# A change to a kernel

A Trainium2 kernel in Tile. Each change is traced through the code before it is run; then its result is given, and at the end why.

## The inputs

From the reference program:

~~~python
D_MODEL = 1024
BATCH = 1
SEQ = 256
DEPTH = 2
ATTN_WIDTH = D_MODEL // 2
HEAD_DIM = 64
ATTN_HEADS = ATTN_WIDTH // HEAD_DIM
DILATED_PAIRS = ((128, 1), (512, 4), (2048, 16))
SSM_WIDTH = D_MODEL - ATTN_WIDTH
SSM_GROUP_CH = 16
SSM_GROUPS = SSM_WIDTH // SSM_GROUP_CH
SSM_STATE = 64
IN_WIDTH = 3 * ATTN_WIDTH + SSM_WIDTH
MOE_GROUPS = 4
EXPERTS_PER_GROUP = 4
N_EXPERTS = MOE_GROUPS * EXPERTS_PER_GROUP
EXPERT_FF = D_MODEL // 4
TOP_K_INNER = 2
RMS_EPS = 1e-6
DT_MIN = 1e-3
DT_MAX = 1e-1
kernel_name = "hymba_s5_dilated_hmoe_trunk"
_drawn_inputs = setup_inputs
def setup_inputs(seed: int = 0) -> dict:
    key = jax.random.key(seed)
    ks = jax.random.split(key, 24)
    nrm = jax.random.normal
    L, D = DEPTH, D_MODEL
    G, P, H = SSM_GROUPS, SSM_STATE, SSM_GROUP_CH
    return {
        "x": nrm(ks[0], (BATCH, SEQ, D), jnp.float32),
        "ln1_g": 1.0 + 0.02 * nrm(ks[1], (L, D), jnp.float32),
        "w_in": nrm(ks[2], (L, D, IN_WIDTH), jnp.float32) * D ** -0.5,
        "lam_re": -0.5 + 0.01 * nrm(ks[3], (L, G, P), jnp.float32),
        "lam_im": jnp.pi * jnp.arange(P, dtype=jnp.float32) + 0.01 * nrm(ks[4], (L, G, P), jnp.float32),
        "log_dt": jax.random.uniform(ks[5], (L, G), jnp.float32, math.log(DT_MIN), math.log(DT_MAX)),
        "b_re": nrm(ks[6], (L, G, P, H), jnp.float32) * (2 * H) ** -0.5,
        "b_im": nrm(ks[7], (L, G, P, H), jnp.float32) * (2 * H) ** -0.5,
        "c_re": nrm(ks[8], (L, G, H, P), jnp.float32) * (2 * P) ** -0.5,
        "c_im": nrm(ks[9], (L, G, H, P), jnp.float32) * (2 * P) ** -0.5,
        "d_skip": nrm(ks[10], (L, G, H), jnp.float32),
        "w_glu": nrm(ks[11], (L, SSM_WIDTH, SSM_WIDTH), jnp.float32) * SSM_WIDTH ** -0.5,
        "gn_attn": 1.0 + 0.02 * nrm(ks[12], (L, ATTN_WIDTH), jnp.float32),
        "gn_ssm": 1.0 + 0.02 * nrm(ks[13], (L, SSM_WIDTH), jnp.float32),
        "w_out": nrm(ks[14], (L, ATTN_WIDTH + SSM_WIDTH, D), jnp.float32) * (ATTN_WIDTH + SSM_WIDTH) ** -0.5,
        "ln2_g": 1.0 + 0.02 * nrm(ks[15], (L, D), jnp.float32),
        "w_router_grp": nrm(ks[16], (L, D, MOE_GROUPS), jnp.float32) * D ** -0.5,
        "b_router_grp": 0.01 * nrm(ks[17], (L, MOE_GROUPS), jnp.float32),
        "w_router_exp": nrm(ks[18], (L, MOE_GROUPS, D, EXPERTS_PER_GROUP), jnp.float32) * D ** -0.5,
        "b_router_exp": 0.01 * nrm(ks[19], (L, MOE_GROUPS, EXPERTS_PER_GROUP), jnp.float32),
        "w_gate": nrm(ks[20], (L, N_EXPERTS, D, EXPERT_FF), jnp.float32) * D ** -0.5,
        "w_up": nrm(ks[21], (L, N_EXPERTS, D, EXPERT_FF), jnp.float32) * D ** -0.5,
        "w_down": nrm(ks[22], (L, N_EXPERTS, EXPERT_FF, D), jnp.float32) * EXPERT_FF ** -0.5,
        "final_g": 1.0 + 0.02 * nrm(ks[23], (D,), jnp.float32),
    }
def setup_inputs(seed=0):
    import zlib
    import numpy as np
    out = dict(_drawn_inputs(seed))
    spreads = {}
    factors = {'lam_re': 64.0,
     'gn_ssm': 2.937,
     'b_router_grp': 23.377,
     'b_router_exp': 18.991,
     'final_g': 8.486,
     'b_im': 2.693,
     'gn_attn': 5.647,
     'ln2_g': 4.114}
    for name, (base, spread) in spreads.items():
        noise = np.random.default_rng([zlib.crc32(name.encode()), seed]).standard_normal(out[name].shape)
        drawn = base * np.exp(spread * noise) if base else spread * noise
        out[name] = __import__('jax').numpy.asarray(drawn.astype(out[name].dtype))
    for name, factor in factors.items():
        out[name] = (out[name] * factor).astype(out[name].dtype)
    return out
~~~

## The kernel

This version passes the check below. Parts that the changes do not touch are left out, as marked.

~~~python
import math
from contextlib import ExitStack
from collections import deque
from itertools import chain
import numpy as np
import concourse.bass as bass
import concourse.tile as tile
from concourse import mybir
from concourse._compat import with_exitstack
F32 = mybir.dt.float32
F32R = mybir.dt.float32r
I32 = mybir.dt.int32
BF16 = mybir.dt.bfloat16
AF = mybir.ActivationFunctionType
ALU = mybir.AluOpType
AX = mybir.AxisListType
PSUM = bass.MemoryType.PSUM
NL = 2
S = 256
D = 1024
EPS = 1e-6
NEG = -1.0e30
MAGIC = 12582912.0
TWO_PI = 2.0 * math.pi
C1 = 6.28125
C2 = TWO_PI - C1
PI_LO = 3.1415925
GELU_C = math.sqrt(2.0 / math.pi)
_SMALL = [
# ... lines 30 to 34 left out
_OFF = {}
# ... lines 36 to 39 left out
N_SMALL = _n
N_FIRST = _OFF["mgs"][0]
EXPERT_UNITS = ["e0a", "e0b"] + [f"e{e + (p != 'd')}{p}" for e in range(15) for p in ("a", "b", "d")] + ["e15d"]
MIX_UNITS = ["oa0", "oa1", "glu", "os0", "os1"]
LAYER_UNITS = [["v0", "v1", "k0", "q0", "u0", "u1", "k1", "q1"] + MIX_UNITS + EXPERT_UNITS,
               ["u0", "u1", "v0", "v1", "k0", "q0", "k1", "q1"] + MIX_UNITS + EXPERT_UNITS]
NU = len(LAYER_UNITS[0])
RAW = 5
HL = 4
@with_exitstack
def trunk(ctx: ExitStack, tc: tile.TileContext, x_d, big_d, small_d, bc_d, fg_d, out_d):
    nc = tc.nc
    ctx.enter_context(tc.manual_schedule())
    V, A, G, PE = nc.vector, nc.scalar, nc.gpsimd, nc.tensor
    sb = ctx.enter_context(tc.tile_pool(name="sb", bufs=1))
    ps = ctx.enter_context(tc.tile_pool(name="ps", bufs=1, space=PSUM))
    def T(shape, tag, dt=F32, bufs=1):
        return sb.tile(shape, dt, tag=tag, name=tag, bufs=bufs)
    def PA():
        return ps.tile([128, 512], F32, tag="pa", name="pa", bufs=2)
    def PS():
        return ps.tile([128, 512], F32, tag="ps", name="ps", bufs=2)
    def PN(tag, bufs=1):
        return ps.tile([128, 512], F32, tag=tag, name=tag, bufs=bufs)
    def quad():
        return [[PN("sc", 2), PN("sc", 2)], [PN("po"), PN("sa")]]
    side = deque()
    def step(n=1):
        for _ in range(n):
            if side:
                side.popleft()()
    def drain():
        while side:
            side.popleft()()
    units = [(l, n) for l in range(NL) for n in LAYER_UNITS[l]]
    uidx = {k: i for i, k in enumerate(units)}
    halves = [(l, n, i) for (l, n) in units for i in range(2)]
    hidx = {k: i for i, k in enumerate(halves)}
    raw = {}
    hl = {}
    cur = {"load": 0, "split": 0}
    def load_to(n):
        while cur["load"] < min(n, len(halves)):
            l, nm, i = halves[cur["load"]]
            t = T([128, 1024], "raw", bufs=RAW)
            nc.sync.dma_start(t, big_d[uidx[(l, nm)], :, i * 1024:(i + 1) * 1024])
            raw[(l, nm, i)] = t
            cur["load"] += 1
    def split_to(n):
        while cur["split"] < min(n, len(halves)):
            l, nm, i = halves[cur["split"]]
            cur["split"] += 1
            load_to(cur["split"])
            if nm != "glu":
                src = raw[(l, nm, i)]
                hi = T([128, 1024], "hi", F32R, bufs=HL)
                A.activation(hi, src, AF.Copy)
                lo = T([128, 1024], "lo", F32R, bufs=HL)
                (G if on_pool(l, cur["split"], nm) else V).tensor_tensor(lo, src, hi, op=ALU.subtract)
                hl[(l, nm, i)] = (hi, lo)
            load_to(cur["split"] + RAW)
    def on_pool(l, n, nm):
        if nm[0] == "e":
            return n % (5 if l + 1 < NL else 4) == 0
        return n <= 2 if l == 0 else n % 2 == 0
    def half(l, nm, i):
        n = hidx[(l, nm, i)] + HL
        if nm[0] != "e":
            n = min(n, hidx[(l, "os1", 1)] + 1)
        split_to(n)
        return hl.pop((l, nm, i))
    def mm3(out, lh, ll, rh, rl, first, last):
        PE.matmul(out, lh, rh, start=first, stop=False)
        PE.matmul(out, lh, rl, start=False, stop=False)
        PE.matmul(out, ll, rh, start=False, stop=last)
    sm = T([128, N_SMALL], "small")
    def C(name, l=None, per=None):
        o, w = _OFF[name]
        if l is not None:
            return sm[:, o + l * per:o + (l + 1) * per]
        return sm[:, o:o + w]
# ... lines 121 to 124 left out
    load_to(2)
    bc0 = [T([128, 2, 16, 16], "bc", bufs=2) for _ in range(2)]
    nc.sync.dma_start(bc0[0], bc_d[0, :, 0:2])
    load_to(4)
    nc.sync.dma_start(sm[:, N_FIRST:], small_d[:, N_FIRST:])
    load_to(RAW)
    nc.sync.dma_start(bc0[1], bc_d[0, :, 2:4])
    ident = C("ident")
    ones = C("ones")
    iota = C("iota")
    smask = C("smask")
    mgs = C("mgs")
    tri16 = T([128, 128], "tri16", BF16)
    ones16 = T([128, 128], "ones16", BF16)
# ... lines 139 to 141 left out
    pw = T([128, 2, 5, W32], "pw")
# ... lines 143 to 149 left out
    lam = sm[:, 0:2 * W32].rearrange("p (c w) -> p c w", c=2)
    def cmul_steps(eng, orr, oi, ar, ai, br, bi, tmp):
        yield eng.tensor_tensor(orr, ar, br, op=ALU.mult)
        yield eng.tensor_tensor(tmp, ai, bi, op=ALU.mult)
        yield eng.tensor_tensor(orr, orr, tmp, op=ALU.subtract)
        yield eng.tensor_tensor(oi, ar, bi, op=ALU.mult)
        yield eng.tensor_tensor(tmp, ai, br, op=ALU.mult)
        yield eng.tensor_tensor(oi, oi, tmp, op=ALU.add)
    def run(it):
        for _ in it:
            pass
    def parameters():
        spare = Ei.rearrange("p a c -> p (a c)")
        used = [0]
        def tmp(n):
            o = used[0]
            used[0] += n * W32
            return spare[:, o:o + n * W32]
        def tmp2(n=1):
            return tmp(2 * n).rearrange("p (c w) -> p c w", c=2)
        pq = [tmp2(4).rearrange("p c (n w) -> p c n w", n=4) for _ in range(2)]
        def vmul(o, a, b):
            V.tensor_tensor(o, a, b, op=ALU.mult)
        def both(v, n):
            return v.unsqueeze(1).to_broadcast([128, 2, n, W32])
        def cmul(o, a, b, n):
            p, q = (v[:, :, 0:n] for v in pq)
            br, bi = (b[:, c] if n == b.shape[2] else b[:, c].to_broadcast([128, n, W32]) for c in range(2))
            vmul(p, a, both(br, n))
            vmul(q, a, both(bi, n))
            V.tensor_tensor(o[:, 0], p[:, 0], q[:, 1], op=ALU.subtract)
            V.tensor_tensor(o[:, 1], q[:, 0], p[:, 1], op=ALU.add)
        yield
        dt = tmp(1)
        A.activation(dt, C("ldt"), AF.Exp)
# ... lines 185 to 189 left out
        V.tensor_scalar(t1, th, 1.0 / TWO_PI, MAGIC, op0=ALU.mult, op1=ALU.add)
        V.tensor_scalar(t1, t1, -MAGIC, None, op0=ALU.add)
        V.scalar_tensor_tensor(th, in0=t1, scalar=-C1, in1=th, op0=ALU.mult, op1=ALU.add)
        V.scalar_tensor_tensor(th, in0=t1, scalar=-C2, in1=th, op0=ALU.mult, op1=ALU.add)
        V.tensor_scalar(th, th, PI_LO, -PI_LO, op0=ALU.min, op1=ALU.max)
        V.scalar_tensor_tensor(t1, in0=th, scalar=-1.0, in1=th, op0=ALU.mult, op1=ALU.max)
        yield
        A.activation(uu[:, 1, 0], th, AF.Sin)
        A.activation(uu[:, 0, 0], t1, AF.Sin, bias=C("halfpi"), scale=-1.0)
        G.memset(pw[:, 0, 0], 1.0)
        G.memset(pw[:, 1, 0], 0.0)
        l2 = tmp2()
        vmul(l2, lam, lam)
        inv = tmp(1)
        V.tensor_tensor(inv, l2[:, 0], l2[:, 1], op=ALU.add)
        V.reciprocal(inv, inv)
        vmul(l2, lam, inv.unsqueeze(1).to_broadcast([128, 2, W32]))
        yield
        vmul(rad, mag, mag)
        vmul(rad, rad, rad)
        vmul(pw[:, :, 1], uu[:, :, 0], mag.unsqueeze(1).to_broadcast([128, 2, W32]))
        nr = tmp2()
        V.tensor_scalar(nr[:, 0], pw[:, 0, 1], -1.0, None, op0=ALU.add)
        A.activation(nr[:, 1], pw[:, 1, 1], AF.Copy)
        A.activation(rev[:, :, 3], pw[:, :, 1], AF.Copy)
        cmul(pw[:, :, 2:3], pw[:, :, 1:2], pw[:, :, 1:2], 1)
        A.activation(rev[:, :, 2], pw[:, :, 2], AF.Copy)
        cmul(pw[:, :, 3:5], pw[:, :, 1:3], pw[:, :, 2:3], 2)
        for k in (3, 4):
            A.activation(rev[:, :, 4 - k], pw[:, :, k], AF.Copy)
        p, q = tmp2(), tmp2()
        vmul(p, nr, l2[:, 0:1].to_broadcast([128, 2, W32]))
        vmul(q, nr, l2[:, 1:2].to_broadcast([128, 2, W32]))
        V.tensor_tensor(co[:, 0], p[:, 0], q[:, 1], op=ALU.add)
        V.tensor_tensor(co[:, 1], p[:, 1], q[:, 0], op=ALU.subtract)
        cmul(lw, rev, co.unsqueeze(2), 4)
        cmul(uu[:, :, 1:2], uu[:, :, 0:1], uu[:, :, 0:1], 1)
        cmul(uu[:, :, 2:3], uu[:, :, 1:2], uu[:, :, 1:2], 1)
    def router_weights():
        G.tensor_copy(tri16, C("tri"))
        G.memset(ones16, 1.0)
        for l in range(NL):
            wv = C("wr", l, 160).rearrange("p (k e) -> p k e", k=8)
            G.tensor_tensor(wrs[:, l], wv, C("ln2", l, 8).unsqueeze(2).to_broadcast([128, 8, 20]), op=ALU.mult)
    CL = [T([128, 16, 128], f"CL{c}") for c in "ri"]
    Er = T([128, 16, 64], "Er")
    Ei = T([128, 16, 64], "Ei")
    Rt = T([128, 16, 64], "Rt")
    G.memset(Rt[:, :, 0:1], 0.0)
    built = {}
    bb = T([128, 2, 16, 16], "bb")
    def compact(eng, l, dr, di, src, tr, ti, hf):
        tm = T([128, 8, 4, 16], "bld_t")
        a = slice(8 * hf, 8 * hf + 8)
        t = slice(16 * l + 8 * hf, 16 * l + 8 * hf + 8)
        sr, si = (src[:, c, a].unsqueeze(2).to_broadcast([128, 8, 4, 16]) for c in range(2))
        lr, li = (v[:, :, t].rearrange("p j a -> p a j").unsqueeze(3).to_broadcast([128, 8, 4, 16]) for v in (tr, ti))
        yield from cmul_steps(eng, dr, di, sr, si, lr, li, tm)
    def load_bc(l, i):
        bt = T([128, 2, 16, 16], "bc", bufs=2)
        nc.scalar.dma_start(bt, bc_d[l, :, 2 * i:2 * i + 2])
        return bt
    def steps_w(l, eng, bt):
        l16 = slice(16 * l, 16 * l + 16)
        bw = built["w"] = T([128, 2, 16, 4, 16], "bw")
        for hf in range(2):
            a = slice(8 * hf, 8 * hf + 8)
            yield from compact(eng, l, bw[:, 0, a], bw[:, 1, a], bt, lw[:, 0], lw[:, 1], hf)
        tb = T([128, 16, 16], "bld_t")
        kr, ki = (v[:, l16].unsqueeze(2).to_broadcast([128, 16, 16]) for v in (co[:, 0], co[:, 1]))
        yield from cmul_steps(eng, bb[:, 0], bb[:, 1], bt[:, 0], bt[:, 1], kr, ki, tb)
    def steps_e(l, eng, tag):
        l16 = slice(16 * l, 16 * l + 16)
        yield V.tensor_copy(Rt[:, :, 1:64], rad[:, l16].unsqueeze(2).to_broadcast([128, 16, 63]))
        eng.tensor_copy(Er[:, :, 0:1], uu[:, 0, 2, l16].unsqueeze(2))
        yield eng.tensor_copy(Ei[:, :, 0:1], uu[:, 1, 2, l16].unsqueeze(2))
        n = 1
        et = T([128, 16, 32], tag)
        while n < 64:
            fr = Er[:, :, n - 1:n].to_broadcast([128, 16, n])
            fi = Ei[:, :, n - 1:n].to_broadcast([128, 16, n])
            it = cmul_steps(eng, Er[:, :, n:2 * n], Ei[:, :, n:2 * n], Er[:, :, 0:n], Ei[:, :, 0:n], fr, fi, et[:, :, 0:n])
            if n < 16:
                run(it)
                yield
            else:
                yield from it
            n *= 2
    def steps_c(l, eng, lag, ct):
        for hf in range(2):
            a = slice(8 * hf, 8 * hf + 8)
            cc = [T([128, 8, 4, 16], f"bld_{c}") for c in "ri"]
            yield from compact(eng, l, cc[0], cc[1], ct, pw[:, 0, 0:4], pw[:, 1, 0:4], hf)
            for _ in range(lag):
                yield
            for c in range(2):
                dst = CL[c].rearrange("p a (j g h) -> p a j g h", j=4, g=2)
                for gs in range(2):
                    m = mgs[:, 2 * c + gs:2 * c + gs + 1]
                    yield A.activation(dst[:, a, :, gs, :], cc[c], AF.Copy, scale=m)
    def tasks_w():
        bw = built["w"]
        Wt = [T([128, 16, 128], f"W{c}") for c in "ri"]
        nats = {}
        def nat(b, c):
            n = T([128, 4, 4, 2, 16], "nat", bufs=2)
            for gs in range(2):
                A.activation(n[:, :, :, gs, :], bw[:, c, 4 * b:4 * b + 4], AF.Copy, scale=mgs[:, gs:gs + 1])
            nats[b, c] = n
        def turn(b, c):
            n = nats.pop((b, c))
            p = PS()
            for q in range(4):
                PE.transpose(p[:, q * 128:(q + 1) * 128], n[:, q].rearrange("p j g h -> p (j g h)"), ident)
            V.tensor_copy(Wt[c][:, 4 * b:4 * b + 4, :].rearrange("p a b -> p (a b)"), p)
        order = [(b, c) for b in range(4) for c in range(2)]
        tasks = [lambda: nat(*order[0])]
        for i in range(8):
            def f(i=i):
                if i < 7:
                    nat(*order[i + 1])
                turn(*order[i])
            tasks.append(f)
        return Wt, tasks
    def tasks_t():
        Tt = T([128, 16, 128], "Wr")
        bm = [T([128, 16, 2, 16], "nat", bufs=2) for _ in range(2)]
        G.memset(Tt, 0.0)
        for c in range(2):
            for gs in range(2):
                A.activation(bm[c][:, :, gs, :], bb[:, c], AF.Copy, scale=mgs[:, gs:gs + 1])
        def f(b):
            p = PS()
            for q in range(4):
                pr = 4 * b + q
                for c in range(2):
                    PE.matmul(p[0:32, q * 128:(q + 1) * 128], bm[c][:, pr].rearrange("p g h -> p (g h)"),
                              CL[c][:, pr, :], start=(c == 0), stop=(c == 1))
            pv = p.rearrange("p (q n) -> p q n", q=4)
            for j in range(4):
                dst = Tt[32 * j:32 * j + 32, 4 * b:4 * b + 4, 32 * j:128]
                src = pv[0:32, :, 0:128 - 32 * j]
                if j % 2 == 0:
                    A.activation(dst, src, AF.Copy)
                else:
                    V.tensor_copy(dst, src)
        return Tt, [lambda b=b: f(b) for b in range(4)]
    def rms_scale(ms, n, mult, width, tag):
        r = T([128, width], tag, bufs=2)
        G.tensor_scalar(r, ms, mult / n, EPS, op0=ALU.mult, op1=ALU.add)
        G.tensor_tensor(r, r, mhalf[:, 0:width], op=ALU.pow)
        return r
    def squares(ms, i, t):
        junk = T([128, 1024], "b1")
        A.activation(junk, x[:, t, :], AF.Square, accum_out=ms[:, i:i + 1])
    def layer(l):
# ... lines 346 to 348 left out
        U = big[:, 3072:4096].rearrange("p (a c) -> p a c", a=16)
        U4 = big[:, 3072:4096].rearrange("p (m a c) -> p m a c", m=4, a=4)
        hn = big[:, 4096:6144].rearrange("p (t d) -> p t d", t=2)
        ZZ = big[:, 4096:6144].rearrange("p (h z a c) -> p h z a c", h=2, z=2, a=8)
        tA, tB = (big[:, o:o + 1024].rearrange("p (a c) -> p a c", a=16) for o in (6144, 7168))
        if l == 0:
            par = parameters()
            next(par)
        for t in range(2):
            ms1 = T([128, 1], f"ms1{t}")
            squares(ms1, 0, t)
            if l == 0 and t == 1:
                next(par)
            rs1 = rms_scale(ms1, D, 1.0, 1, f"rs1{t}")
            V.tensor_scalar(hn[:, t, :], x[:, t, :], rs1, None, op0=ALU.mult)
        hh = T([128, 8, S], "b1", F32R)
        hlo = T([128, 8, S], "b2", F32R)
# ... lines 366 to 371 left out
                PE.transpose(o, hn[:, t, k * 128:(k + 1) * 128], ident)
        for k in range(8):
            o = tp[k // 2][:, (k % 2) * 256:(k % 2) * 256 + 256]
            A.activation(hh[:, k, :], o, AF.Copy, scale=ln1[:, k:k + 1])
            V.scalar_tensor_tensor(hlo[:, k, :], in0=o, scalar=ln1[:, k:k + 1], in1=hh[:, k, :],
                                   op0=ALU.mult, op1=ALU.subtract)
        if l == 0:
            run(par)
            router_weights()
            run(steps_w(0, G, bc0[0]))
            run(steps_e(0, G, "bld_r"))
            sc_ = steps_c(0, G, 0, bc0[1])
        def proj_t(nm, pull):
            p = PA()
            for i in range(2):
                wh, wl = half(l, nm, i)
                for kk in range(4):
                    k = 4 * i + kk
                    for m in range(2):
                        c = slice(kk * 256 + m * 128, kk * 256 + m * 128 + 128)
                        o = p[:, m * 256:(m + 1) * 256]
                        PE.matmul(o, wh[:, c], hh[:, k, :], start=(k == 0 and m == 0), stop=False, skip_group_check=True)
                        PE.matmul(o, wh[:, c], hlo[:, k, :], start=False, stop=False, skip_group_check=True)
                        PE.matmul(o, wl[:, c], hh[:, k, :], start=False, stop=(k == 7), skip_group_check=True)
                    step(pull(k))
            return p
        def project_u(i, pull):
            p = proj_t(f"u{i}", pull).rearrange("p (m c j) -> p m c j", m=2, j=4)
            for pl in range(4):
                for j in range(4):
                    dst = U4[32 * j:32 * j + 32, 2 * i:2 * i + 2, pl, :]
                    src = p[32 * pl:32 * pl + 32, :, :, j]
                    if (4 * pl + j) % 3 == 0:
                        A.activation(dst, src, AF.Copy)
                    else:
                        V.tensor_copy(dst, src)
        SS = T([128, 2, 16, 64], "b7")
        Sr, Si = SS[:, 0], SS[:, 1]
        def clear():
            G.memset(Sr[:, :, 0:1], 0.0)
            G.memset(Si[:, :, 0:1], 0.0)
        def states(hf):
            hs = slice(8 * hf, 8 * hf + 8)
            vv = []
            def vmat():
                for c in range(2):
                    vv.append(PS())
                    for q in range(8):
                        pr = 8 * hf + q
                        PE.matmul(vv[c][:, q * 64:(q + 1) * 64], Wt[c][:, pr, :], U[:, pr, :], start=True, stop=True)
            zr, zi = ZZ[:, hf, 0], ZZ[:, hf, 1]
            a, b = tA[:, hs], tB[:, hs]
            er, ei = Er[:, hs], Ei[:, hs]
            s0, s1 = slice(0, 63), slice(1, 64)
            def fl(ap):
                return ap.rearrange("p a c -> p (a c)")
            def v3(c):
                return vv[c].rearrange("p (a c) -> p a c", a=8)
            def tt(o, i0, i1, op):
                V.tensor_tensor(o, i0, i1, op=op)
            def scan(o, i):
                V.tensor_tensor_scan(fl(o), fl(Rt[:, hs]), fl(i), 0.0, op0=ALU.mult, op1=ALU.add)
            return [
                vmat,
                lambda: (tt(zr, v3(0), er, ALU.mult), tt(a, v3(1), ei, ALU.mult)),
                lambda: (tt(zi, v3(1), er, ALU.mult), tt(b, v3(0), ei, ALU.mult)),
                lambda: (tt(zr, zr, a, ALU.add), tt(zi, zi, b, ALU.subtract)),
                lambda: (scan(a, zr), scan(b, zi)),
                lambda: (tt(Sr[:, hs, s1], a[:, :, s0], er[:, :, s0], ALU.mult),
                         tt(zr[:, :, s0], b[:, :, s0], ei[:, :, s0], ALU.mult)),
                lambda: (tt(Si[:, hs, s1], b[:, :, s0], er[:, :, s0], ALU.mult),
                         tt(zi[:, :, s0], a[:, :, s0], ei[:, :, s0], ALU.mult)),
                lambda: (tt(Sr[:, hs, s1], Sr[:, hs, s1], zr[:, :, s0], ALU.subtract),
                         tt(Si[:, hs, s1], Si[:, hs, s1], zi[:, :, s0], ALU.add)),
            ]
        def project_v(pull):
            pv = [PN("sc", 2) for _ in range(2)]
            for n in range(2):
                for i in range(2):
                    wh, wl = half(l, f"v{n}", i)
                    for kk in range(2):
                        k = 4 * n + 2 * i + kk
                        c = slice(kk * 512, kk * 512 + 512)
                        for t in range(2):
                            ts = slice(t * 128, t * 128 + 128)
                            mm3(pv[t], hh[:, k, ts], hlo[:, k, ts], wh[:, c], wl[:, c], k == 0, k == 7)
                        step(pull(k))
            for t in range(2):
                A.activation(vt[:, t, :], pv[t], AF.Copy)
        at = {}
        wk = T([128, 2048], "b8")
        wkn = {"s": 0, "t": 0, "q": 0, "z": 0}
        def WK(kind):
            base, w = {"s": (0, 384), "t": (768, 384), "q": (1536, 256), "z": (0, 256)}[kind]
            i = wkn[kind] % 2
            wkn[kind] += 1
            return wk[:, base + i * w:base + i * w + w]
# ... lines 469 to 471 left out
        def attn_a(h):
            hp, r = h // 2, slice(64 * (h % 2), 64 * (h % 2) + 64)
            qT, kT = qk[:, 0, hp, :], qk[:, 1, hp, :]
            sc = PN("sc", 2)
            PE.matmul(sc[:, 0:128], qT[r, 0:128], kT[r, 0:128], start=True, stop=True)
            PE.matmul(sc[:, 128:384], qT[r, 128:256], kT[r, 0:256], start=True, stop=True)
            pm = WK("s")
            mx = T([128, 2], "att_m", bufs=2)
            for qt, c in parts:
                V.tensor_tensor_reduce(out=pm[:, c], in0=sc[:, c], in1=smask[:, c], scale=1.0, scalar=NEG,
                                       op0=ALU.add, op1=ALU.max, accum_out=mx[:, qt:qt + 1])
            nm = T([128, 2], "att_n", bufs=2)
# ... lines 484 to 489 left out
        def attn_n(h):
            pm, ss = at[h]
            rd = T([128, 2], "att_r", bufs=2)
            V.reciprocal(rd, ss)
            for qt, c in parts:
                V.tensor_scalar(pm[:, c], pm[:, c], rd[:, qt:qt + 1], None, op0=ALU.mult)
        def attn_b(h):
            pm, ss = at[h]
            pt = PN("sc", 2)
            for b in range(3):
                PE.transpose(pt[:, b * 128:(b + 1) * 128], pm[:, b * 128:(b + 1) * 128], ident)
            pT = WK("t")
            A.activation(pT, pt[:, 0:384], AF.Copy)
            at[h] = pT
        def attn_c(h):
# ... lines 505 to 509 left out
            hc = slice(h * 64, h * 64 + 64)
            PE.matmul(po[r, 0:256], vt[:, 0, hc], pT[:, 0:256], start=True, stop=False)
            PE.matmul(po[r, 128:256], vt[:, 1, hc], pT[:, 256:384], start=False, stop=True)
            if h % 2:
                sq = WK("q")
                A.activation(sq, po, AF.Square)
                A.activation(at["oh"][:, hp, :], po, AF.Copy, scale=gna[:, hp:hp + 1])
                V.scalar_tensor_tensor(at["ol"][:, hp, :], in0=po, scalar=gna[:, hp:hp + 1], in1=at["oh"][:, hp, :],
                                       op0=ALU.mult, op1=ALU.subtract)
                at["sq", hp] = sq
        def attn_d(hp):
            sq = at.pop(("sq", hp))
            for t in range(2):
                PE.matmul(sa[:, t:t + 1], sq[:, t * 128:(t + 1) * 128], ones[:, 0:1],
                          start=(hp == 0 and t == 0), stop=(hp == 3), skip_group_check=True)
        GT = tA.rearrange("p a c -> p (a c)").rearrange("p (m t) -> p m t", m=4)
        GT5 = GT.rearrange("p m (c j) -> p m c j", j=4)
        dsk = C("dsk", l, 16)
        def outputs(hf):
            hs = slice(8 * hf, 8 * hf + 8)
            y, w = ZZ[:, hf, 0], ZZ[:, hf, 1]
            d = {}
            def ymat():
                py = d["p"] = PS()
                for q in range(8):
                    pr = 8 * hf + q
                    o = py[:, q * 64:(q + 1) * 64]
                    PE.matmul(o, Tt[:, pr, :], U[:, pr, :], start=True, stop=False)
                    PE.matmul(o, CL[0][:, pr, :], Sr[:, pr, :], start=False, stop=False)
                    PE.matmul(o, CL[1][:, pr, :], Si[:, pr, :], start=False, stop=True)
                V.tensor_tensor(y, U[:, hs, :], dsk[:, hs].unsqueeze(2).to_broadcast([128, 8, 64]), op=ALU.mult)
            def g1():
                V.tensor_tensor(y, y, d["p"].rearrange("p (a c) -> p a c", a=8), op=ALU.add)
                A.activation(w, y, AF.Square)
            def g2():
                V.tensor_scalar(w, w, 0.044715, 1.0, op0=ALU.mult, op1=ALU.add)
                V.tensor_tensor(w, w, y, op=ALU.mult)
                A.activation(w, w, AF.Tanh, scale=GELU_C)
            def g3():
                V.scalar_tensor_tensor(y, in0=w, scalar=1.0, in1=y, op0=ALU.add, op1=ALU.mult)
            yv = y.rearrange("p (m a) c -> p m a c", m=2)
            def turn(pl):
                for j in range(4):
                    dst = GT5[32 * pl:32 * pl + 32, 2 * hf:2 * hf + 2, :, j]
                    src = yv[32 * j:32 * j + 32, :, pl, :]
                    if (pl + j) % 2 == 0:
                        A.activation(dst, src, AF.Copy, scale=0.5)
                    else:
                        V.tensor_scalar(dst, src, 0.5, None, op0=ALU.mult)
            return [ymat, g1, g2, g3], [lambda pl=pl: turn(pl) for pl in range(4)]
        def project(nm, pull):
            p = proj_t(nm, pull)
            w, i = (1 if nm[0] == "k" else 0), int(nm[1])
            dst = qk[:, w, 2 * i:2 * i + 2, :].rearrange("p a b -> p (a b)")
            A.activation(dst, p, AF.Copy)
        def new_out(tag):
            ohl = T([128, 2, 4, S], tag, F32R)
            at["oh"], at["ol"] = ohl[:, 0], ohl[:, 1]
        def tasks(f, n):
            return [lambda i=i: f(i) for i in range(n)]
        fa, fn, fb_, fc, fd = (tasks(f, n) for f, n in ((attn_a, 8), (attn_n, 8), (attn_b, 8), (attn_c, 8), (attn_d, 4)))
        o0, g0 = outputs(0)
        o1, g1 = outputs(1)
        st0, st1 = states(0), states(1)
        first = [fa[0], fn[0], fa[1], fb_[0], fn[1], fa[2], fc[0], fb_[1], fn[2], fa[3], fc[1], fb_[2], fn[3], fd[0],
                 fc[2], fb_[3], fc[3]]
        second = [fa[4], fn[4], fa[5], fb_[4], fn[5], fa[6], fc[4], fb_[5], fn[6], fa[7], fc[5], fb_[6], fn[7], fd[2],
                  fc[6], fb_[7], fc[7], fd[3]]
        def mix(a, b, n):
            out, b = [], list(b)
            for i, f in enumerate(a):
                out.append(f)
                if i % n == n - 1 and b:
                    out.append(b.pop(0))
            return out + b
        def each(n):
            return lambda k: n
        def every(n):
            return lambda k: 1 if k % n == n - 1 else 0
        def out_half(nm, k, xh_, xl_, po, pull):
            wh, wl = half(l, f"{nm}{k // 2}", k % 2)
            for t in range(2):
                ts = slice(t * 128, t * 128 + 128)
                for c in range(2):
                    cs = slice(c * 512, c * 512 + 512)
                    mm3(po[t][c], xh_[:, k, ts], xl_[:, k, ts], wh[:, cs], wl[:, cs], k == 0, k == 3)
                    step(pull)
        def add_out(po, rs, t):
            for c in range(2):
                xs = x[:, t, c * 512:c * 512 + 512]
                V.scalar_tensor_tensor(xs, in0=po[t][c], scalar=rs[:, t:t + 1], in1=xs, op0=ALU.mult, op1=ALU.add)
        def attn_scale():
            msa = T([128, 2], "msa")
            V.tensor_copy(msa, sa[:, 0:2])
            return rms_scale(msa, 512, 1.0, 2, "rsa")
        def one(it):
            return lambda: next(it, None)
        def scans():
            return [clear] + st0[:5] + st1[:5] + st0[5:] + st1[5:]
        if l == 0:
            project_v(each(0))
            project("k0", each(0))
            Wt, tw = tasks_w()
            side.extend(tw)
            project("q0", each(1))
            project_u(0, every(2))
            drain()
            side.append(lambda: new_out("bw"))
            side.extend(first[:12])
            project_u(1, each(1))
            side.extend(scans())
            side.extend(first[12:])
            side.append(fd[1])
            side.extend([one(sc_)] * 8)
            project("k1", each(2))
            project("q1", each(2))
            drain()
            run(sc_)
            Tt, tt_ = tasks_t()
            side.extend(tt_ + [o0[0], o1[0]])
            drain()
        else:
            Wt, tw = tasks_w()
            side.extend(tw)
            project_u(0, every(2))
            project_u(1, every(2))
            side.extend(scans())
            project_v(each(1))
            project("k0", every(2))
            project("q0", every(2))
            drain()
            Tt, tt_ = tasks_t()
            new_out("Wi")
            side.extend(mix(first, tt_ + [o0[0], o1[0]], 2) + [fd[1]])
            project("k1", each(1))
            project("q1", each(2))
            drain()
        side.extend(mix(second, [o0[1], o1[1], o0[2], o1[2], o0[3], o1[3]], 3))
        po = [[PA(), PA()], [PS(), PS()]]
        for k in range(2):
            out_half("oa", k, at["oh"], at["ol"], po, 3)
        drain()
        rsa = attn_scale()
        side.extend(g0 + g1)
        for k in range(2, 4):
            out_half("oa", k, at["oh"], at["ol"], po, 1)
        for t in range(2):
            side.append(lambda t=t: add_out(po, rsa, t))
        drain()
        def zbank():
            return PN("sc", 2)
# ... lines 661 to 667 left out
        def glu_sum(mo):
            for t in range(2):
                PE.matmul(ss_[:, t:t + 1], sqs[mo][:, t * 128:(t + 1) * 128], ones[:, 0:1],
                          start=(mo == 0 and t == 0), stop=(mo == 3), skip_group_check=True)
        for mo in range(4):
            if mo % 2 == 0:
# ... lines 674 to 690 left out
        def ssm_scale():
            glu_sum(2)
            glu_sum(3)
            mss = T([128, 2], "mss")
            V.tensor_copy(mss, ss_[:, 0:2])
            rss = rms_scale(mss, 512, 0.25, 2, "rss")
            rss2 = T([128, 2], "rss2")
            G.tensor_scalar(rss2, rss, 0.5, None, op0=ALU.mult)
            return rss2
# ... lines 700 to 704 left out
        def turn_x(t):
            for q in range(2):
                p = PS()
                for k in range(4):
                    kk = 4 * q + k
                    PE.transpose(p[:, k * 128:(k + 1) * 128], x[:, t, kk * 128:(kk + 1) * 128], ident)
                dst = xT[:, t, 4 * q:4 * q + 4, :].rearrange("p k n -> p (k n)")
                if q == 0:
                    A.activation(dst, p, AF.Copy)
                else:
                    V.tensor_copy(dst, p)
        def logits(t):
            for k in range(8):
                PE.matmul(lg[:, t * 20:t * 20 + 20], xT[:, t, k, :], wrs[:, l, k, :], start=(k == 0), stop=(k == 7))
# ... lines 719 to 742 left out
        def split_h2(t):
            V.scalar_tensor_tensor(h2l[:, t, :], in0=x[:, t, :], scalar=rs2[:, t:t + 1], in1=h2h[:, t, :],
                                   op0=ALU.mult, op1=ALU.subtract)
        for t in range(2):
            A.activation(h2h[:, t, :], x[:, t, :], AF.Copy, scale=rs2[:, t:t + 1])
        def R(name, shape, dt=F32):
            return T(shape, "rt_" + name, dt)
# ... lines 750 to 755 left out
        def b4(ap):
            return ap.unsqueeze(2).to_broadcast([128, 2, 4])
        def first_max(v, nm):
            m = R(nm + "m", [128, 2])
            V.tensor_reduce(m, v, axis=AX.X, op=ALU.max)
            o = R(nm + "o", [128, 2, 4])
            V.tensor_tensor(o, v, b4(m), op=ALU.is_equal)
            V.scalar_tensor_tensor(o, in0=o, scalar=-16.0, in1=i4, op0=ALU.mult, op1=ALU.add)
            n = R(nm + "n", [128, 2])
            V.tensor_reduce(n, o, axis=AX.X, op=ALU.min)
            V.tensor_tensor(o, o, b4(n), op=ALU.is_equal)
            return m, o
# ... lines 768 to 783 left out
        V.tensor_reduce(pos, pos4, axis=AX.X, op=ALU.add)
        OO = T([128, 2, 1024], "b8", F32R)
        O = OO[:, 0].rearrange("p (t g s) -> p t g s", t=2, g=4)
        OT = OO[:, 1].rearrange("p (g t) -> p g t", g=4)
# ... lines 788 to 809 left out
        V.tensor_tensor(gd, gl, b4(gm), op=ALU.subtract)
        A.activation(gd, gd, AF.Exp)
        gs_ = R("gs", [128, 2])
        V.tensor_reduce(gs_, gd, axis=AX.X, op=ALU.add)
# ... lines 814 to 817 left out
        V.tensor_reduce(sel, sel4.rearrange("p t g e -> p t e g"), axis=AX.X, op=ALU.add)
        m1, o1 = first_max(sel, "a")
        sel2 = R("sel2", [128, 2, 4])
        V.scalar_tensor_tensor(sel2, in0=o1, scalar=NEG, in1=sel, op0=ALU.mult, op1=ALU.add)
        m2, o2 = first_max(sel2, "b")
        e2 = R("e2", [128, 2])
        V.tensor_tensor(e2, m2, m1, op=ALU.subtract)
        A.activation(e2, e2, AF.Exp)
        w1 = R("w1", [128, 2])
        V.scalar_tensor_tensor(w1, in0=e2, scalar=1.0, in1=gs_, op0=ALU.add, op1=ALU.mult)
        V.reciprocal(w1, w1)
        V.tensor_scalar(w1, w1, 0.5, None, op0=ALU.mult)
        w2 = R("w2", [128, 2])
        V.tensor_tensor(w2, w1, e2, op=ALU.mult)
        gt = R("gt", [128, 2, 4])
        V.tensor_tensor(gt, o1, b4(w1), op=ALU.mult)
        V.tensor_tensor(o2, o2, b4(w2), op=ALU.mult)
        V.tensor_tensor(gt, gt, o2, op=ALU.add)
        Of = O.bitcast(F32)
        gw = R("gw", [128, 16])
        def gate_weights():
            pg = PN("po")
            for g in range(4):
                for t in range(2):
                    PE.matmul(pg[:, g * 4:g * 4 + 4], Of[:, t, g, :], gt[:, t, :], start=(t == 0), stop=(t == 1))
            V.tensor_copy(gw, pg[:, 0:16])
        def turn_slots(g2):
            p = PS()
            for g in range(2):
                for t in range(2):
                    PE.transpose(p[:, g * 256 + t * 128:g * 256 + t * 128 + 128], Of[:, t, 2 * g2 + g, :], ident)
            A.activation(OT[:, 2 * g2:2 * g2 + 2, :].rearrange("p g t -> p (g t)"), p, AF.Copy)
        if l + 1 < NL:
            bt, ct = (load_bc(l + 1, i) for i in range(2))
            steps = chain(steps_w(l + 1, G, bt), steps_e(l + 1, G, "bld_r"), steps_c(l + 1, G, 2, ct))
        else:
            steps = iter(())
        exf = T([128, 2, 2, 256], "b1")
        exr = T([128, 2, 2, 256], "b2", F32R)
        def act_gate(ph, gwe, th_, a):
            A.activation(th_, ph[:, 0:256], AF.Tanh, scale=0.5)
            V.scalar_tensor_tensor(th_, in0=th_, scalar=1.0, in1=ph[:, 0:256], op0=ALU.add, op1=ALU.mult)
            V.scalar_tensor_tensor(a, in0=ph[:, 256:512], scalar=gwe, in1=th_, op0=ALU.mult, op1=ALU.mult)
        def act_turn(ph, a):
            for f in range(2):
                PE.transpose(ph[:, f * 128:(f + 1) * 128], a[:, f * 128:(f + 1) * 128], ident)
        def act_split(ph, i):
            ah, al = exr[:, i, 0], exr[:, i, 1]
            A.activation(ah, ph[:, 0:256], AF.Copy)
            V.tensor_tensor(al, ph[:, 0:256], ah, op=ALU.subtract)
            return ah, al
        py = {}
        def gate_up(e, between=None):
            g = e // 4
            ph = PA()
            for n in range(2):
                for i in range(2):
                    if n == 1 and i == 1 and between is not None:
                        between()
                    next(steps, None)
                    wh, wl = half(l, f"e{e}{'ab'[n]}", i)
                    for kk in range(2):
# ... lines 880 to 917 left out
            def between():
                act_turn(ph, exf[:, e % 2, 1])
                got.append(act_split(ph, e % 2))
# ... lines 921 to 1005 left out
        V.scalar_tensor_tensor(o, in0=x[:, t, :], scalar=rsf[:, t:t + 1], in1=fg, op0=ALU.mult, op1=ALU.mult)
        nc.sync.dma_start(out_d[t * 128:(t + 1) * 128, :], o)
def _lay_out(inp):
# ... lines 1009 to 1037 left out
    def chunks(v, n):
        return v.reshape(NL, n, 128).transpose(2, 0, 1).reshape(128, NL * n)
    def states(v):
        return v.reshape(NL, 16, 2, 64).transpose(2, 3, 0, 1).reshape(128, NL * 16)
# ... lines 1042 to 1046 left out
    s = {
# ... lines 1048 to 1052 left out
        "iota4": np.broadcast_to(np.tile(np.arange(4, dtype=f) + 16.0, 2), (128, 8)),
# ... lines 1054 to 1067 left out
    small = np.concatenate([s[k] for k, _ in _SMALL], axis=1)
    def nat(v):
        return v.reshape(NL, 16, 2, 64, 16).transpose(0, 2, 3, 1, 4).reshape(NL, 128, 16, 16)
    ct = [a[k].transpose(0, 1, 3, 2) for k in ("c_re", "c_im")]
# ... lines 1072 to 1080 left out
_ARGS = ["x", "big", "small", "bc", "fg"]
def kernel(**inputs):
# ... lines 1083 to 1087 left out
    for name in _ARGS:
        v = np.ascontiguousarray(laid[name])
        arrays[f"in_{name}_dram"] = v
        args.append(nc.dram_tensor(f"in_{name}_dram", v.shape, mybir.dt.from_np(v.dtype), kind="ExternalInput").ap())
    args.append(nc.dram_tensor("out_0_dram", (S, D), F32, kind="ExternalOutput").ap())
# ... lines 1093 to 1097 left out
~~~

## The check

Each version is built for the chip and then run in the instruction-level simulator with its race detector on. The run must end, and the outputs must be finite and agree with the reference within bounds. A version can fail by a data race, a semaphore race, a deadlock, NaN or inf, wrong values, a read of memory that it has not written, or a refusal by the build. The simulator fills memory that was never written with NaN and refuses most reads of bytes that still belong to an earlier tile. Tile gives a tile its slot at its first write; tiles of one tag take their slots in the order in which the code first writes them, while other ready work may be reordered; a deadlock over slots is found when the kernel is built. The race detector takes semaphore waits and drains, with what follows from them, as order. Queue order serves between TensorE's matmuls and transposes, except in the row-tile case below; on another engine it does not order a compute instruction's write after an earlier compute instruction's read, whatever the distance. It also counts as data races, when nothing orders them, two engines on one PSUM bank and 32-partition quadrant, reads included; two matmuls from different row tiles of one tiling mode into one bank and quadrant; and two Pool instructions in which different Q7 cores both read or both write the same 16 partitions, the cores being counted from each operand's start partition. A wait on an engine's compute instruction covers its earlier compute instructions. Most reads of SBUF or PSUM bytes last written under another tensor's name are refused, padding included.

## Change 1, to the kernel above

~~~diff
--- before.py
+++ after.py
@@ -101,7 +101,9 @@
     def on_pool(l, n, nm):
         if nm[0] == "e":
             return n % (5 if l + 1 < NL else 4) == 0
-        return n <= 2 if l == 0 else n % 2 == 0
+        if l == 0:
+            return n <= 2 or (n % 2 == 0 and (nm in ("k1", "q1") or nm[0] == "o"))
+        return n % 2 == 0
     def half(l, nm, i):
         n = hidx[(l, nm, i)] + HL
         if nm[0] != "e":
@@ -208,22 +210,28 @@
         vmul(rad, mag, mag)
         vmul(rad, rad, rad)
         vmul(pw[:, :, 1], uu[:, :, 0], mag.unsqueeze(1).to_broadcast([128, 2, W32]))
+        yield
         nr = tmp2()
         V.tensor_scalar(nr[:, 0], pw[:, 0, 1], -1.0, None, op0=ALU.add)
         A.activation(nr[:, 1], pw[:, 1, 1], AF.Copy)
         A.activation(rev[:, :, 3], pw[:, :, 1], AF.Copy)
         cmul(pw[:, :, 2:3], pw[:, :, 1:2], pw[:, :, 1:2], 1)
         A.activation(rev[:, :, 2], pw[:, :, 2], AF.Copy)
+        yield
         cmul(pw[:, :, 3:5], pw[:, :, 1:3], pw[:, :, 2:3], 2)
         for k in (3, 4):
             A.activation(rev[:, :, 4 - k], pw[:, :, k], AF.Copy)
+        yield
         p, q = tmp2(), tmp2()
         vmul(p, nr, l2[:, 0:1].to_broadcast([128, 2, W32]))
         vmul(q, nr, l2[:, 1:2].to_broadcast([128, 2, W32]))
         V.tensor_tensor(co[:, 0], p[:, 0], q[:, 1], op=ALU.add)
         V.tensor_tensor(co[:, 1], p[:, 1], q[:, 0], op=ALU.subtract)
+        yield
         cmul(lw, rev, co.unsqueeze(2), 4)
+        yield
         cmul(uu[:, :, 1:2], uu[:, :, 0:1], uu[:, :, 0:1], 1)
+        yield
         cmul(uu[:, :, 2:3], uu[:, :, 1:2], uu[:, :, 1:2], 1)
     def router_weights():
         G.tensor_copy(tri16, C("tri"))
@@ -238,8 +246,8 @@
     G.memset(Rt[:, :, 0:1], 0.0)
     built = {}
     bb = T([128, 2, 16, 16], "bb")
-    def compact(eng, l, dr, di, src, tr, ti, hf):
-        tm = T([128, 8, 4, 16], "bld_t")
+    def compact(eng, l, dr, di, src, tr, ti, hf, tm=None):
+        tm = tm if tm is not None else T([128, 8, 4, 16], "bld_t")
         a = slice(8 * hf, 8 * hf + 8)
         t = slice(16 * l + 8 * hf, 16 * l + 8 * hf + 8)
         sr, si = (src[:, c, a].unsqueeze(2).to_broadcast([128, 8, 4, 16]) for c in range(2))
@@ -258,13 +266,13 @@
         tb = T([128, 16, 16], "bld_t")
         kr, ki = (v[:, l16].unsqueeze(2).to_broadcast([128, 16, 16]) for v in (co[:, 0], co[:, 1]))
         yield from cmul_steps(eng, bb[:, 0], bb[:, 1], bt[:, 0], bt[:, 1], kr, ki, tb)
-    def steps_e(l, eng, tag):
+    def steps_e(l, eng):
         l16 = slice(16 * l, 16 * l + 16)
         yield V.tensor_copy(Rt[:, :, 1:64], rad[:, l16].unsqueeze(2).to_broadcast([128, 16, 63]))
         eng.tensor_copy(Er[:, :, 0:1], uu[:, 0, 2, l16].unsqueeze(2))
         yield eng.tensor_copy(Ei[:, :, 0:1], uu[:, 1, 2, l16].unsqueeze(2))
         n = 1
-        et = T([128, 16, 32], tag)
+        et = T([128, 16, 32], "bld_t")
         while n < 64:
             fr = Er[:, :, n - 1:n].to_broadcast([128, 16, n])
             fi = Ei[:, :, n - 1:n].to_broadcast([128, 16, n])
@@ -275,11 +283,11 @@
             else:
                 yield from it
             n *= 2
-    def steps_c(l, eng, lag, ct):
+    def steps_c(l, eng, lag, ct, tm=None):
         for hf in range(2):
             a = slice(8 * hf, 8 * hf + 8)
             cc = [T([128, 8, 4, 16], f"bld_{c}") for c in "ri"]
-            yield from compact(eng, l, cc[0], cc[1], ct, pw[:, 0, 0:4], pw[:, 1, 0:4], hf)
+            yield from compact(eng, l, cc[0], cc[1], ct, pw[:, 0, 0:4], pw[:, 1, 0:4], hf, tm)
             for _ in range(lag):
                 yield
             for c in range(2):
@@ -312,12 +320,14 @@
             tasks.append(f)
         return Wt, tasks
     def tasks_t():
-        Tt = T([128, 16, 128], "Wr")
-        bm = [T([128, 16, 2, 16], "nat", bufs=2) for _ in range(2)]
-        G.memset(Tt, 0.0)
-        for c in range(2):
-            for gs in range(2):
-                A.activation(bm[c][:, :, gs, :], bb[:, c], AF.Copy, scale=mgs[:, gs:gs + 1])
+        bm = []
+        def start():
+            built["t"] = T([128, 16, 128], "Wr")
+            G.memset(built["t"], 0.0)
+            bm.extend(T([128, 16, 2, 16], "nat", bufs=2) for _ in range(2))
+            for c in range(2):
+                for gs in range(2):
+                    A.activation(bm[c][:, :, gs, :], bb[:, c], AF.Copy, scale=mgs[:, gs:gs + 1])
         def f(b):
             p = PS()
             for q in range(4):
@@ -327,13 +337,13 @@
                               CL[c][:, pr, :], start=(c == 0), stop=(c == 1))
             pv = p.rearrange("p (q n) -> p q n", q=4)
             for j in range(4):
-                dst = Tt[32 * j:32 * j + 32, 4 * b:4 * b + 4, 32 * j:128]
+                dst = built["t"][32 * j:32 * j + 32, 4 * b:4 * b + 4, 32 * j:128]
                 src = pv[0:32, :, 0:128 - 32 * j]
                 if j % 2 == 0:
                     A.activation(dst, src, AF.Copy)
                 else:
                     V.tensor_copy(dst, src)
-        return Tt, [lambda b=b: f(b) for b in range(4)]
+        return [start] + [lambda b=b: f(b) for b in range(4)]
     def rms_scale(ms, n, mult, width, tag):
         r = T([128, width], tag, bufs=2)
         G.tensor_scalar(r, ms, mult / n, EPS, op0=ALU.mult, op1=ALU.add)
@@ -375,12 +385,6 @@
             A.activation(hh[:, k, :], o, AF.Copy, scale=ln1[:, k:k + 1])
             V.scalar_tensor_tensor(hlo[:, k, :], in0=o, scalar=ln1[:, k:k + 1], in1=hh[:, k, :],
                                    op0=ALU.mult, op1=ALU.subtract)
-        if l == 0:
-            run(par)
-            router_weights()
-            run(steps_w(0, G, bc0[0]))
-            run(steps_e(0, G, "bld_r"))
-            sc_ = steps_c(0, G, 0, bc0[1])
         def proj_t(nm, pull):
             p = PA()
             for i in range(2):
@@ -401,7 +405,7 @@
                 for j in range(4):
                     dst = U4[32 * j:32 * j + 32, 2 * i:2 * i + 2, pl, :]
                     src = p[32 * pl:32 * pl + 32, :, :, j]
-                    if (4 * pl + j) % 3 == 0:
+                    if j % 2 == 0:
                         A.activation(dst, src, AF.Copy)
                     else:
                         V.tensor_copy(dst, src)
@@ -427,8 +431,8 @@
                 return ap.rearrange("p a c -> p (a c)")
             def v3(c):
                 return vv[c].rearrange("p (a c) -> p a c", a=8)
-            def tt(o, i0, i1, op):
-                V.tensor_tensor(o, i0, i1, op=op)
+            def tt(o, i0, i1, op, eng=V):
+                eng.tensor_tensor(o, i0, i1, op=op)
             def scan(o, i):
                 V.tensor_tensor_scan(fl(o), fl(Rt[:, hs]), fl(i), 0.0, op0=ALU.mult, op1=ALU.add)
             return [
@@ -439,10 +443,10 @@
                 lambda: (scan(a, zr), scan(b, zi)),
                 lambda: (tt(Sr[:, hs, s1], a[:, :, s0], er[:, :, s0], ALU.mult),
                          tt(zr[:, :, s0], b[:, :, s0], ei[:, :, s0], ALU.mult)),
-                lambda: (tt(Si[:, hs, s1], b[:, :, s0], er[:, :, s0], ALU.mult),
-                         tt(zi[:, :, s0], a[:, :, s0], ei[:, :, s0], ALU.mult)),
+                lambda: (tt(Si[:, hs, s1], b[:, :, s0], er[:, :, s0], ALU.mult, G),
+                         tt(zi[:, :, s0], a[:, :, s0], ei[:, :, s0], ALU.mult, G)),
                 lambda: (tt(Sr[:, hs, s1], Sr[:, hs, s1], zr[:, :, s0], ALU.subtract),
-                         tt(Si[:, hs, s1], Si[:, hs, s1], zi[:, :, s0], ALU.add)),
+                         tt(Si[:, hs, s1], Si[:, hs, s1], zi[:, :, s0], ALU.add, G)),
             ]
         def project_v(pull):
             pv = [PN("sc", 2) for _ in range(2)]
@@ -534,7 +538,7 @@
                 for q in range(8):
                     pr = 8 * hf + q
                     o = py[:, q * 64:(q + 1) * 64]
-                    PE.matmul(o, Tt[:, pr, :], U[:, pr, :], start=True, stop=False)
+                    PE.matmul(o, built["t"][:, pr, :], U[:, pr, :], start=True, stop=False)
                     PE.matmul(o, CL[0][:, pr, :], Sr[:, pr, :], start=False, stop=False)
                     PE.matmul(o, CL[1][:, pr, :], Si[:, pr, :], start=False, stop=True)
                 V.tensor_tensor(y, U[:, hs, :], dsk[:, hs].unsqueeze(2).to_broadcast([128, 8, 64]), op=ALU.mult)
@@ -552,7 +556,7 @@
                 for j in range(4):
                     dst = GT5[32 * pl:32 * pl + 32, 2 * hf:2 * hf + 2, :, j]
                     src = yv[32 * j:32 * j + 32, :, pl, :]
-                    if (pl + j) % 2 == 0:
+                    if pl % 2 == 0:
                         A.activation(dst, src, AF.Copy, scale=0.5)
                     else:
                         V.tensor_scalar(dst, src, 0.5, None, op0=ALU.mult)
@@ -607,8 +611,15 @@
         def scans():
             return [clear] + st0[:5] + st1[:5] + st0[5:] + st1[5:]
         if l == 0:
-            project_v(each(0))
-            project("k0", each(0))
+            side.extend([one(par)] * 8)
+            project_v(each(1))
+            drain()
+            router_weights()
+            run(steps_w(0, G, bc0[0]))
+            run(steps_e(0, G))
+            sc_ = steps_c(0, V, 0, bc0[1], tA[:, 0:8].rearrange("p a (j h) -> p a j h", j=4))
+            side.extend([one(sc_)] * 22)
+            project("k0", each(3))
             Wt, tw = tasks_w()
             side.extend(tw)
             project("q0", each(1))
@@ -617,16 +628,11 @@
             side.append(lambda: new_out("bw"))
             side.extend(first[:12])
             project_u(1, each(1))
-            side.extend(scans())
-            side.extend(first[12:])
-            side.append(fd[1])
-            side.extend([one(sc_)] * 8)
+            tt_ = tasks_t()
+            side.extend([clear] + mix(st0[:5] + st1[:3], first[12:], 2) + mix(st1[3:5] + st0[5:] + st1[5:], tt_, 2)
+                        + [fd[1], o0[0], o1[0]])
             project("k1", each(2))
             project("q1", each(2))
-            drain()
-            run(sc_)
-            Tt, tt_ = tasks_t()
-            side.extend(tt_ + [o0[0], o1[0]])
             drain()
         else:
             Wt, tw = tasks_w()
@@ -638,7 +644,7 @@
             project("k0", every(2))
             project("q0", every(2))
             drain()
-            Tt, tt_ = tasks_t()
+            tt_ = tasks_t()
             new_out("Wi")
             side.extend(mix(first, tt_ + [o0[0], o1[0]], 2) + [fd[1]])
             project("k1", each(1))
@@ -849,7 +855,7 @@
             A.activation(OT[:, 2 * g2:2 * g2 + 2, :].rearrange("p g t -> p (g t)"), p, AF.Copy)
         if l + 1 < NL:
             bt, ct = (load_bc(l + 1, i) for i in range(2))
-            steps = chain(steps_w(l + 1, G, bt), steps_e(l + 1, G, "bld_r"), steps_c(l + 1, G, 2, ct))
+            steps = chain(steps_w(l + 1, G, bt), steps_e(l + 1, G), steps_c(l + 1, G, 2, ct))
         else:
             steps = iter(())
         exf = T([128, 2, 2, 256], "b1")
~~~

### Trace

1. The hunks in order.
 - `on_pool`: in layer 0 some `lo` subtractions move to Pool (even `n`, units k1, q1, o*).
 - `parameters`: six new `yield` lines.
 - `compact`/`steps_c`: optional scratch `tm`.
 - `steps_e`: `et` moves from tag "bld_r" to "bld_t".
 - `tasks_t`: the tile on "Wr" and the "nat" tiles are made in a `start` task, the first of them held as `built["t"]`.
 - The block after `hh`/`hlo` is removed.
 - `project_u` and `turn`: ACT/DVE choice changes.
 - `states`: three multiplies/adds move to Pool.
 - `ymat`: reads `built["t"]`.
 - Layer 0 schedule is reordered; layer 1 gets `tt_ = tasks_t()`; the chain calls `steps_e` without a tag.

2. Pool subtractions. Do they make a cycle? `half` splits up to `hidx + 4`, so the newest `lo` takes the slot of half `hidx - 1`. The matmuls of that half are already issued, and whatever they wait on was issued earlier still. The operands `lo, src, hi` are SBUF, legal for Pool. The order of `half` calls in layer 0 is still v0 v1 k0 q0 u0 u1 k1 q1, so the raw, hi and lo slots turn over as before.

3. Does `par` finish? Layer entry calls `next(par)` once, which stops at the `yield` before `dt`. The call at `t == 1` runs through the printed `th` lines to the `yield` before Sin (part of `parameters` is left out; no printed line shows a further yield there). Remaining segments: Sin; rad and pw1; nr and pw2; pw3-4; co; lw; uu1; uu2. That is eight, the last ending the generator. `side.extend([one(par)] * 8)` gives eight, `project_v(each(1))` pulls one for each of k = 0..7, and `drain()` follows. So `uu[:, :, 2]`, `co`, `lw` and `rad` are all written before `run(steps_w(...))` and `run(steps_e(0, G))`.

4. Is `Ei` overwritten while it is scratch? `spare` is a view of `Ei`, and `steps_e` writes `Ei` only after the drain, so the program order is the old one. `project_v` reads only `hh`, `hlo` and the weight halves, and needs nothing from `par`. `router_weights` still precedes the router by a wide distance.

5. Tag "bld_t", bufs 1. Per layer the writes go `tm` (hf 0), `tm` (hf 1), `tb`, `et`, then in layer 1's chain `steps_c`'s two `tm`. Each is finished in code before the next is first written, because the generators run in sequence. Sizes are 512, 512, 256 and 512 floats, so the slot does not grow. Both printed callers of `steps_e` drop the tag.

6. `steps_c(0, V, 0, bc0[1], tA[:, 0:8]...)`. `tA` is `big[:, 6144:7168]` as [128,16,64]; eight of those rows split as j=4, h=16 give [128,8,4,16], the shape of `dr`. In `cmul_steps`, `tmp` is written by the second instruction before the third reads it, so nothing unwritten is read. `hn` lies at 4096:6144 and does not overlap. The DVE operands have three free dimensions at most and start at partition 0.
 Is the scratch still live when `states` writes `a`? Each `hf` has 6 + 4 yields, 20 in total, and the 21st call ends it. `side` gets 22 and `project("k0", each(3))` makes 24 pulls. So `CL` is complete before `tasks_w`, and the scratch is dead before `scan` work. The remaining write-after-read lies inside one tile, where the dependency is tracked.

7. `Wr` in layer 0. Can `G.memset(built["t"], 0.0)` wait on a reader that comes later in code? `Wt[0]` is last read by `vmat` of `st1`, index 0 of `st1[:3]`, in the first `mix`. The second `mix` puts `start` after `st1[3]` and `st1[4]`. The reader is earlier, so the wait can be met. The eight a-items take four of the five `tt_` tasks; the fifth follows after `st1[7]`, and only then come `fd[1]`, `o0[0]`, `o1[0]`. Thus `ymat` finds `built["t"]`, `CL`, `Sr` and `Si` all written. The two "nat" tiles come after all eight `turn`s were drained.

8. PSUM tag "ps", two slots. `st0[0]` takes both and reads end at `st0[2]`; `st1[0]` takes both and reads end at `st1[2]`. The interleaved attention tasks printed use "sc" and `po`/`sa`; part of `attn_a` and `attn_c` is left out. `f(0..3)` use one each, then `o0[0]` and `o1[0]` hold both. `out_half` writes PS at t=1 after 6 pulls, with `o0[1]` at index 3; its second PS after 9, with `o1[1]` at index 7. Both holders are read by then, so no slot wait points forward.

9. Attention order. The first `mix` takes `fn[3], fd[0], fc[2], fb_[3], fc[3]` in their old order, and `fd[1]` comes after `fc[3]`. `new_out("bw")` is queued after the drain that finishes every `nat` read of `bw`. `U` is full, because the scan tasks are queued only once `project_u(1, ...)` has returned.

10. Pool in `states`. `Si`, `zi`, `a`, `b`, `er` and `ei` are SBUF views over partitions 0-127; the Trainium skill bars Pool from PSUM only, and `vv` is not touched there. DVE's `scan(b, zi)` reads `zi` before Pool overwrites it, and Pool's `tt(Si...)` feeds Pool's final add. Both are dependencies on tiles, which get semaphores. Each Q7 core keeps its own 16 partitions here. `tt`'s default `eng=V` leaves the other calls alone.

11. Layer 1 and engine choice. `start` now follows `first[1]` in a `mix` of 17 items with eight openings for seven tasks. The scans drained before, so `Wr` is free and `ymat` still comes after `f(3)`. The `project_u` copies split ACT and DVE by `j` on the same PSUM bank; those pairs are ordered per bank. The skill says different engines may not share a bank and quadrant at once, and the bank-level tracking covers that. `turn` touches SBUF alone.

12. Weighing. No step reaches a failure. The riskiest new access is `steps_e` reading `uu[:, :, 2]` after exactly eight pulls of `par`; it closes by `side.extend([one(par)] * 8)` against eight remaining segments, short of a yield in the left-out lines. Next is `Tt` in `Wr`, closed by `st1[0]` preceding `start`. The arithmetic is unchanged apart from engine, so the forecast is a pass.

Verdict before the run: it passes the check (chance of passing: 85 in 100).

### Result

The version passed the check.

## Why change 1 passed

A near version deadlocked:

~~~text
DeadlockException: Deadlock detected!
Tile Wr_794 (needed by I-797, InstMemset from kernel.py::325) is waiting for a slot of tag 'Wr' (without tag= or offset=, a tile's tag is its name) of pool 'sb' (bufs=1); all of that tag's slots are held by Wr_454.
Tile raw_807 (needed by I-808, InstDMACopy from kernel.py::85) is waiting for a slot of tag 'raw' (without tag= or offset=, a tile's tag is its name) of pool 'sb' (bufs=5); all of that tag's slots are held by raw_521, raw_589, raw_625, raw_672, raw_729.
[cut]
~~~

From that version to this one (the hunks that bear on the fault; 4 others are left out):

~~~diff
--- before.py
+++ after.py
@@ -321,10 +321,12 @@
         return Wt, tasks
     def tasks_t():
-        Tt = T([128, 16, 128], "Wr")
-        bm = [T([128, 16, 2, 16], "nat", bufs=2) for _ in range(2)]
-        G.memset(Tt, 0.0)
-        for c in range(2):
-            for gs in range(2):
-                A.activation(bm[c][:, :, gs, :], bb[:, c], AF.Copy, scale=mgs[:, gs:gs + 1])
+        bm = []
+        def start():
+            built["t"] = T([128, 16, 128], "Wr")
+            G.memset(built["t"], 0.0)
+            bm.extend(T([128, 16, 2, 16], "nat", bufs=2) for _ in range(2))
+            for c in range(2):
+                for gs in range(2):
+                    A.activation(bm[c][:, :, gs, :], bb[:, c], AF.Copy, scale=mgs[:, gs:gs + 1])
         def f(b):
             p = PS()
@@ -627,5 +629,5 @@
             side.extend(first[:12])
             project_u(1, each(1))
-            Tt, tt_ = tasks_t()
+            tt_ = tasks_t()
             side.extend([clear] + mix(st0[:5] + st1[:3], first[12:], 2) + mix(st1[3:5] + st0[5:] + st1[5:], tt_, 2)
                         + [fd[1], o0[0], o1[0]])
~~~

The riskiest place is the reuse of the one-slot tag "Wr" in layer 0. `Wt` holds it until the last `vmat`, in `st1[0]`, which is now queued in `side` by `side.extend([clear] + mix(st0[:5] + st1[:3], first[12:], 2) + ...`.

In the near version `tasks_t()` itself ran `G.memset(Tt, 0.0)`, before that list was queued. The memset needs the slot of `Wt[0]`, whose release needs the `vmat` matmuls that come later in the code. The message names this: `Wr_794`, needed by an InstMemset, waits while `Wr_454` holds the slot. The raw line likely follows: Pool work behind the memset, such as a later `lo` subtraction, cannot go on, so raw slots stay held; the message does not name that link.

In this version the tile and memset sit in `start`, the first task of `tt_`. The second `mix` places it after `st1[3]`, `st1[4]`, hence after `st1[0]`. `f` and `ymat` read `built["t"]`, set by then.

The rule, a slot taken at first write in code order, comes from the check; that the new tile waits while the slot's holder still has it comes from the message. In the kernel before the change, every scan task had run by the end of the `drain()` that stood before `tasks_t()`.

On a chip. No chip run of this version is shown, and a pass in the simulator leaves that open.

The trace in hindsight. Step 7 decided it: it asks whether the memset can wait on a reader later in the code and places `start` behind `st1[0]`, exactly the near version's fault.

Step 5's list of writes to "bld_t" holds: layer 0's `steps_c` takes its scratch from `tA`, as step 6 says, so only layer 1's chain adds two more `tm`. 

Recounted: eight `par` segments against eight pulls, 20 yields and a 21st call, 24 pulls in `project("k0", each(3))`, five `tt_` tasks. Step 3 rests partly on left-out lines of `parameters`, steps 8 and 9 on attention code; the pass settles these for the simulator.

To carry over. When tile building moves ahead of queued tasks, check for each one-slot tag that the first write of the new tile stands, in executed code order, after the last queued read of the old one.
